# A change to a kernel

A Trainium2 kernel in Tile. Each change is traced through the code before it is run; then its result is given, and at the end why.

## The inputs

From the reference program:

~~~python
D_MODEL = 1024
BATCH = 1
SEQ = 512
DEPTH = 2
GRID_W = 64
CTX_LEN = 256
N_MIXERS = 3
N_HEADS = 16
N_KV_HEADS = 4
HEAD_DIM = 64
Q_PER_KV = N_HEADS // N_KV_HEADS
WINDOW = 128
ATTN_BLOCK = 128
ATTN_SCALE = HEAD_DIM ** -0.5
ROPE_BASE = 10000.0
ROPE_FREQS = HEAD_DIM // 4
CHUNK = 128
GMLP_WIDTH = D_MODEL
GMLP_GROUPS = 8
GMLP_GROUP_DIM = GMLP_WIDTH // GMLP_GROUPS
CONV_WIDTH = 3
N_EXPERTS = 16
N_EXPERT_GROUPS = 4
EXPERTS_PER_GROUP = N_EXPERTS // N_EXPERT_GROUPS
TOP_K = 2
D_EXPERT = 512
MOE_BLOCK = 128
ALPHA = (2 * DEPTH) ** 0.25
BETA = (8 * DEPTH) ** -0.25
LN_EPS = 1e-5
kernel_name = "hybrid_dit_interleaved_moe"
_drawn_inputs = setup_inputs
def setup_inputs(seed: int = 0) -> dict:
    key = jax.random.key(seed)
    keys = jax.random.split(key, 32)
    kgen = (keys[i] for i in range(32))
    D = D_MODEL
    def nrm(shape, scale):
        return jax.random.normal(next(kgen), shape, jnp.float32) * scale
    n_a = len(range(0, DEPTH, N_MIXERS))
    n_b = len(range(1, DEPTH, N_MIXERS))
    n_c = len(range(2, DEPTH, N_MIXERS))
    qkv_width = (N_HEADS + 2 * N_KV_HEADS) * HEAD_DIM
    return {
        "x": nrm((BATCH, SEQ, D), 1.0),
        "c": nrm((BATCH, D), 1.0),
        "ctx": nrm((BATCH, CTX_LEN, D), 1.0),
        "c_ctx": nrm((D,), 1.0),
        "w_mod": nrm((DEPTH, D, 6 * D), 0.5 * D ** -0.5),
        "b_mod": nrm((DEPTH, 6 * D), 0.02),
        "ln1_g": 1.0 + nrm((DEPTH, D), 0.02),
        "ln1_b": nrm((DEPTH, D), 0.02),
        "ln2_g": 1.0 + nrm((DEPTH, D), 0.02),
        "ln2_b": nrm((DEPTH, D), 0.02),
        "router_w": nrm((D, N_EXPERTS), D ** -0.5),
        "router_bias": nrm((N_EXPERTS,), 0.01),
        "moe_w1": nrm((DEPTH, N_EXPERTS, D, D_EXPERT), D ** -0.5),
        "moe_w3": nrm((DEPTH, N_EXPERTS, D, D_EXPERT), D ** -0.5),
        "moe_w2": nrm((DEPTH, N_EXPERTS, D_EXPERT, D), BETA * D_EXPERT ** -0.5),
        "a_w_qkv": nrm((n_a, D, qkv_width), D ** -0.5),
        "a_w_o": nrm((n_a, N_HEADS * HEAD_DIM, D), BETA * (N_HEADS * HEAD_DIM) ** -0.5),
        "a_sink": nrm((n_a, N_HEADS), 0.5),
        "b_w_in": nrm((n_b, D, 2 * GMLP_WIDTH), D ** -0.5),
        "b_b_in": nrm((n_b, 2 * GMLP_WIDTH), 0.02),
        "b_ln_g": 1.0 + nrm((n_b, GMLP_WIDTH), 0.02),
        "b_ln_b": nrm((n_b, GMLP_WIDTH), 0.02),
        "b_w_s": nrm((n_b, GMLP_GROUPS, CHUNK, CHUNK), 0.5 * CHUNK ** -0.5),
        "b_b_s": 1.0 + nrm((n_b, CHUNK, GMLP_GROUPS), 0.02),
        "b_w_out": nrm((n_b, GMLP_WIDTH, D), BETA * GMLP_WIDTH ** -0.5),
        "c_w_in": nrm((n_c, D, 3 * D), D ** -0.5),
        "c_w_conv": nrm((n_c, CONV_WIDTH, D), CONV_WIDTH ** -0.5),
        "c_w_out": nrm((n_c, D, D), BETA * D ** -0.5),
    }
def setup_inputs(seed=0):
    import zlib
    import numpy as np
    out = dict(_drawn_inputs(seed))
    spreads = {}
    factors = {'ctx': 5.907,
     'b_mod': 3.123,
     'a_sink': 64.0,
     'b_b_in': 8.0,
     'b_ln_g': 64.0,
     'b_ln_b': 64.0,
     'b_b_s': 38.935,
     'router_bias': 2.708}
    for name, (base, spread) in spreads.items():
        noise = np.random.default_rng([zlib.crc32(name.encode()), seed]).standard_normal(out[name].shape)
        drawn = base * np.exp(spread * noise) if base else spread * noise
        out[name] = jnp.asarray(drawn.astype(out[name].dtype))
    for name, factor in factors.items():
        out[name] = (out[name] * factor).astype(out[name].dtype)
    return out
~~~

## The kernel

This version passes the check below. Parts that the changes do not touch are left out, as marked.

~~~python
import math
from contextlib import ExitStack, contextmanager
import concourse.bass as bass
import concourse.tile as tile
from concourse import mybir
from concourse._compat import with_exitstack
F32 = mybir.dt.float32
F32R = mybir.dt.float32r
BF = mybir.dt.bfloat16
I32 = mybir.dt.int32
AF = mybir.ActivationFunctionType
OP = mybir.AluOpType
AX = mybir.AxisListType
ALPHA = 4.0 ** 0.25
EPS = 1e-5
D = 1024
T = 512
NT = 4
E = 16
NEG = -1.0e30
OOB = 16384.0
NS, NP, NU = 28, 12, 8
LOOK = 25
VIS = ([(-1, 128), (-1, 128), (0, 128), (1, 128), (6, 64), (7, 64), (2, 128), (3, 128), (8, 64), (9, 64), (4, 128),
# ... lines 25 to 27 left out
NOV = 10
NR = E - 2
def units_of(l):
    r, row = [], NOV * 128
    for v, (_, cap) in enumerate(VIS[l]):
        for o in range(0, cap, 128):
            r.append((v, o, min(128, cap - o), row))
            row += r[-1][2]
    return r, row
UNITS = [units_of(l)[0] for l in range(2)]
ZR = [units_of(l)[1] - 128 for l in range(2)]
C_ID, C_COS, C_SIN, C_T16, C_PAIR, C_MISC, C_CAP, C_KEEP = 0, 128, 384, 640, 896, 912, 944, 1072
C_MP, C_MN, C_IOTA, C_TRI, C_SEL, C_SELX, C_END = 1072, 1200, 1328, 1456, 1584, 1712, 1840
def make_consts():
# ... lines 42 to 53 left out
    sgn = np.tile(np.concatenate([-np.ones(16), np.ones(16)]), 2)[None, :]
# ... lines 55 to 79 left out
def hybrid_kernel(ctx: ExitStack, tc: tile.TileContext, A, out):
    nc = tc.nc
    V, SC, PE, GP, SP = nc.vector, nc.scalar, nc.tensor, nc.gpsimd, nc.sync
    cst = ctx.enter_context(tc.tile_pool(name="cst", bufs=1))
    S = ctx.enter_context(tc.tile_pool(name="s", bufs=NS))
    XP = ctx.enter_context(tc.tile_pool(name="xp", bufs=6))
    sm = ctx.enter_context(tc.tile_pool(name="sm", bufs=1))
    ps = ctx.enter_context(tc.tile_pool(name="ps", bufs=2, space=bass.MemoryType.PSUM))
    dr = ctx.enter_context(tc.tile_pool(name="dr", bufs=1, space=bass.MemoryType.DRAM))
    pass
    uid = [0]
    def nid():
        uid[0] += 1
        return uid[0]
    def slot(shape, dt=F32, nm="s"):
        return S.tile(shape, dt, name=f"{nm}{nid()}", tag="s")
    def xslot(shape, dt=F32, nm="x"):
        return XP.tile(shape, dt, name=f"{nm}{nid()}", tag="x")
    def pslot():
        return PP[0].tile([128, 640], F32, name=f"P{nid()}", tag="P")
    def hslot(shape, dt=F32, nm="h"):
        return PP[0].tile(shape, dt, name=f"{nm}{nid()}", tag="h")
    def uslot(shape, dt=F32, nm="u"):
        return PP[0].tile(shape, dt, name=f"{nm}{nid()}", tag="u")
    def psA():
        return ps.tile([128, 1024], F32, name=f"pa{nid()}", tag="A", bufs=2)
    def psB():
        return ps.tile([128, 512], F32, name=f"pb{nid()}", tag="B", bufs=2)
    def psT(dt=F32):
        return ps.tile([128, 512], dt, name=f"pt{nid()}", tag="T", bufs=2)
    def small(shape, dt=F32, nm="m", bufs=2):
        return sm.tile(shape, dt, name=f"{nm}_{nid()}", tag=nm, bufs=bufs)
    def tt2(shape, dt=F32, nm="t"):
        return sm.tile(shape, dt, name=f"{nm}_{nid()}", tag="t2", bufs=9)
# ... lines 114 to 118 left out
    for j in range(48):
        pieces += [("mt", 1, j)]
        if 20 <= j < 20 + 2 * NOV and j % 2:
            pieces += [("zero", (j - 20) // 2)]
    pieces += [("wo", j) for j in range(8)]
    def moe_pieces(l):
        r, us = [], UNITS[l]
        def use(v, js):
            r.extend(p for p in [("moe", l, v, j) for j in js] if p not in r)
        for i, (v, o, n, row) in enumerate(us):
            use(v, range(8))
            if i:
                use(us[i - 1][0], range(8, 12))
            if i == 1:
                use(v, range(8, 12))
        use(us[-1][0], range(8, 12))
        return r
# ... lines 136 to 140 left out
    KSPLIT = ("qkv", "wo", "winv", "winu", "wout")
    raws, pairs, wdma = {}, {}, [None]
    issued, nsplit = [0], [0]
    LS, LR = [4], [8]
    limit = [pos["moe", 0, 2, 0]]
    regs = {}
    def issue(n):
        while issued[0] < min(n, limit[0]):
# ... lines 149 to 154 left out
            if p[0] == "zero":
                with tc.issue_after(wdma[0].ins):
                    SP.dma_start(ydr[p[1] * 128:(p[1] + 1) * 128, :].rearrange("p (a b) -> p a b", b=128),
                                 zero[:, None, :].to_broadcast([128, D // 128, 128]))
# ... lines 159 to 166 left out
            issued[0] += 1
    why = "an expert's number, and a count of blocks that the number of tokens bounds"
    def fetch(l, r, j, t):
        if (l, r) not in regs:
            regs[l, r] = nc.values_load(RT[l]["int"][0:1, r:r + 1], engines=[mybir.EngineType.SP], min_val=0,
                                        max_val=E - 1, skip_runtime_bounds_check_because=why)
        SP.dma_start(t, A["moe"][l, bass.ds(regs[l, r], 1), j].rearrange("a p n -> (a p) n"))
    def split(src):
        hi = slot([128, 1024], F32R, "wh")
        lo = slot([128, 1024], F32R, "wl")
        SC.copy(hi, src)
        V.tensor_sub(lo, src, hi.bitcast(F32))
        return hi, lo
    def ensure_split(n):
        while nsplit[0] < min(n, limit[0]):
            p = pieces[nsplit[0]]
            if p[0] not in KSPLIT:
                if p[0] == "zero":
                    issue(nsplit[0] + 1)
                elif nsplit[0] not in used:
                    return
            else:
                issue(nsplit[0] + 1)
                pairs[p] = split(raws[p])
            nsplit[0] += 1
    used = set()
    def raw(*p):
        i = pos[p]
        used.add(i)
        issue(i + 1)
        return raws[p]
    def hl(*p):
        ensure_split(pos[p] + 1)
        return pairs[p]
    def adv(*p):
        i = pos[p]
        issue(i + 1 + LR[0])
        ensure_split(i + 1 + LS[0])
        issue(i + 1 + LS[0] + LR[0])
    zero = cst.tile([128, 128], F32, name="zero")
    GP.memset(zero, 0.0)
    cols = cst.tile([128, 328], F32, name="cols")
    SP.dma_start(cols, A["cols"])
# ... lines 210 to 217 left out
    cc = cst.tile([128, C_KEEP], F32, name="cc")
    SP.dma_start(cc, A["consts"][:, :C_KEEP])
    issue(10)
    sinkv = cst.tile([128, 16], F32, name="sinkv")
    SP.dma_start(sinkv, A["sink"].to_broadcast([128, 16]))
    rb = cst.tile([128, 16], F32, name="rb")
    SP.dma_start(rb, A["rbias"].to_broadcast([128, 16]))
    onesf = cst.tile([128, 128], F32, name="onesf")
    GP.memset(onesf, 1.0)
    idf = cc[:, C_ID:C_ID + 128]
    cs = cst.tile([128, 8, 32], F32, name="cs")
    SC.activation(cs[:, :, 0:16], cvec[:, 0:8, None].to_broadcast([128, 8, 16]), AF.Silu)
    SC.activation(cs[:, :, 16:32], cvec[:, 8:16, None].to_broadcast([128, 8, 16]), AF.Silu)
    sel2 = cst.tile([128, 2], F32R, name="sel2")
    V.tensor_copy(sel2[:, 0:1], ct[:, C_SEL - C_KEEP:C_SEL - C_KEEP + 1])
    V.tensor_copy(sel2[:, 1:2], ct[:, C_SELX - C_KEEP:C_SELX - C_KEEP + 1])
    idr = cst.tile([128, 128], F32R, name="idr")
    V.tensor_copy(idr, idf)
    idb = cst.tile([128, 128], BF, name="idb")
    V.tensor_copy(idb, idf)
    mk = cst.tile([128, 2, 128], BF, name="mk")
    V.tensor_copy(mk.rearrange("p a b -> p (a b)"), ct[:, C_MP - C_KEEP:C_MP - C_KEEP + 256])
    iotab = cst.tile([128, 128], BF, name="iotab")
    V.tensor_copy(iotab, ct[:, C_IOTA - C_KEEP:C_IOTA - C_KEEP + 128])
    trib = cst.tile([128, 128], BF, name="trib")
    V.tensor_copy(trib, ct[:, C_TRI - C_KEEP:C_TRI - C_KEEP + 128])
    onesb = cst.tile([128, 128], BF, name="onesb")
    V.memset(onesb, 1.0)
    selr = cst.tile([128, 128], F32R, name="selr")
    V.tensor_copy(selr, ct[:, C_SEL - C_KEEP:C_SEL - C_KEEP + 128])
    nsink = cst.tile([128, 16], F32, name="nsink")
    V.tensor_scalar(nsink, sinkv, -1.0, None, op0=OP.mult)
    aux = cst.tile([128, 4, 4], BF, name="aux")
    GP.memset(aux, 0.0)
    V.tensor_copy(aux[:, :, 0], cc[:, C_MISC:C_MISC + 1].to_broadcast([128, 4]))
    V.tensor_copy(aux[:, :, 1], cc[:, C_MISC + 1:C_MISC + 5])
    GP.memset(aux[:, :, 2], 1.0)
    mdr = dr.tile([8, D], F32, name="mdr")
    hdr = dr.tile([T, D], F32, name="hdr")
    ydr = dr.tile([max(ZR) + 1, D], F32, name="ydr")
    for z in ZR:
        SP.dma_start(ydr[z:z + 1, :].rearrange("o (a b) -> (o a) b", b=128), zero[0:8, :])
    mcol = cst.tile([128, 16, 2], F32, name="mcol")
    mv = [cst.tile([128, 48], F32, name=f"mv{l}") for l in range(2)]
# ... lines 262 to 290 left out
    def gemt(l, j):
# ... lines 292 to 294 left out
        else:
            GP.tensor_mul(w, w, srow[0])
            SC.activation(w, w, AF.Identity, accum_out=mv[l][:, j:j + 1])
        adv("mt", l, j)
# ... lines 299 to 311 left out
    def load_row(ap, nm="row", alloc=slot, q=SC):
        t = alloc([128, D], F32, nm)
        q.dma_start(t, ap.to_broadcast([128, D]))
        return t
# ... lines 316 to 322 left out
    def hsplit(src, hi, lo, k, col, n):
        g, b = mcol[:, 8 + k, col:col + 1], mcol[:, k, col:col + 1]
        tmp = tt2([128, 512], F32, "ht")[:, :n]
        V.tensor_scalar(tmp, src, g, b, op0=OP.mult, op1=OP.add)
        SC.activation(hi, src, AF.Identity, bias=b, scale=g)
        V.tensor_sub(lo, tmp, hi.bitcast(F32))
    cT, hT = {}, {}
    att = ExitStack()
    PP = [att.enter_context(tc.tile_pool(name="ph", bufs=8))]
# ... lines 332 to 347 left out
    def proj(p, h, i, w, c):
        r = slice(i * 128, (i + 1) * 128)
        for j in range(4):
            wh, wl = hl(w, 4 * c + j)
            for kk in range(2):
                k = 2 * j + kk
                hh, hlo = h[k]
                o = slice(kk * 512, kk * 512 + 512)
                PE.matmul(p, hh[:, r], wh[:, o], start=(k == 0), stop=False)
                PE.matmul(p, hh[:, r], wl[:, o], start=False, stop=False)
                PE.matmul(p, hlo[:, r], wh[:, o], start=False, stop=(k == 7))
    def rope(p, t, nh):
        n = nh * 64
        t1 = tt2([128, 512], F32, "rp1")[:, :n]
        t2 = tt2([128, 512], F32, "rp2")[:, :n]
# ... lines 363 to 379 left out
    def flush():
        while todo:
            todo.pop(0)()
# ... lines 383 to 396 left out
        V.tensor_tensor(kl, kv_, kh.bitcast(F32), op=OP.subtract)
        def tail():
            for s, src in ((0, kh), (1, kl)):
                pt = psT(F32R)
                for g in range(4):
                    PE.transpose(pt[:, g * 128:(g + 1) * 128], src[:, g].rearrange("p a d -> p (a d)"), idr)
                pv = pt.bitcast(F32).rearrange("p (g n) -> p g n", g=4)
                cp = SC.copy if s == 0 else V.tensor_copy
                if i < 4:
                    for b in range(2):
                        cp(kT[s][b][:, :, i * 128:(i + 1) * 128], pv[:, 2 * b:2 * b + 2])
                else:
                    cp(kTc[s][:, :, (i - 4) * 128:(i - 3) * 128], pv)
# ... lines 410 to 414 left out
    def gem(n):
        for _ in range(n):
            if nmod[0] < 96:
                gemt(nmod[0] // 48, nmod[0] % 48)
                nmod[0] += 1
# ... lines 420 to 431 left out
        def tail():
            for s in range(2):
                pt = psT(F32R)
                for h in range(4):
                    PE.transpose(pt[:, h * 128:(h + 1) * 128], qbs[s][:, h].rearrange("p a d -> p (a d)"), idr)
                (SC.copy if s == 0 else V.tensor_copy)(qT[c, t][:, s * 4:s * 4 + 4, :],
                                                       pt.bitcast(F32).rearrange("p (g n) -> p g n", g=4))
# ... lines 439 to 445 left out
    OT = {}
    LR[0] = 6
    def att_unit(t, p, prev):
# ... lines 449 to 452 left out
        P = {}
# ... lines 454 to 482 left out
    def att_pv(t, p, P, kbs, es):
        po = psB()
        dg = [tt2([128, 4, 128], F32, "dg") for _ in range(2)]
        for a in range(2):
            GP.tensor_tensor(dg[a], idf[:, None, :].to_broadcast([128, 4, 128]),
                             es[:, a * 4:a * 4 + 4, None].to_broadcast([128, 4, 128]), op=OP.mult)
        nb = len(kbs)
        late = []
        for i, kb in enumerate(kbs):
# ... lines 492 to 499 left out
            def mm(i=i, kb=kb, tl=tl):
                for a in range(2):
                    g = 2 * p + a
                    PE.matmul(po[a * 64:(a + 1) * 64, :], Vt[kb // 3][:, kb % 3, g * 64:(g + 1) * 64], tl[:, a, :],
                              start=(i == 0), stop=(i == nb - 1), skip_group_check=True)
            if late:
                late.pop()()
# ... lines 507 to 520 left out
    PP[0] = att.enter_context(tc.tile_pool(name="pp", bufs=NP))
# ... lines 522 to 531 left out
    PP[0] = ctx.enter_context(tc.tile_pool(name="pu", bufs=NU))
    def ln_stats(z, w):
        st = small([128, 2, 6], F32, w + "st")
        for i in range(2):
            V.bn_stats(st[:, i, :], z[:, i * 512:(i + 1) * 512])
        return ln_rstd(st, w)
    def ln_rstd(st, w):
        mv = small([128, 2], F32, w + "mv")
        V.bn_aggr(mv, st)
        v = small([128, 3], F32, w + "nv")
        V.tensor_scalar(v[:, 0:1], mv[:, 1:2], EPS, None, op0=OP.add)
        y = newton([v[:, i:i + 1] for i in range(3)], w)
        nmr = small([128, 1], F32, w + "nm")
        V.scalar_tensor_tensor(nmr, mv[:, 0:1], -1.0, y, op0=OP.mult, op1=OP.mult)
        return y, nmr
    @contextmanager
    def in_order(*engines):
        traced = nc.cur_bb.bb.instructions
        n = len(traced)
        yield
        before = {}
        for i in traced[n:]:
            for e in engines:
                if i.engine == e.engine:
                    if e in before:
                        tc.add_manual_dep(i, before[e].name, mybir.DependencyInfo(
                            mybir.DependencyClass.NoSync, mybir.DependencyReason.DATA), reason="order")
                    before[e] = i
    def last_norm(l, X, py, gf):
        R = RT[l]
# ... lines 562 to 568 left out
        def rows(t, u, y):
            for n in range(2):
                PE.matmul(o[t][n], R["oT"][n * 64:n * 64 + 64, u, t * 128:(t + 1) * 128], y[n * 64:n * 64 + 64, :],
                          start=(u == 0), stop=(u == 1))
        for t in range(4):
            rows(t, 0, R["yp"])
        def add(t, n):
            ns = slice(n * 512, n * 512 + 512)
            V.scalar_tensor_tensor(X[t][:, ns], o[t][n], 1.0, X[t][:, ns], op0=OP.mult, op1=OP.add,
                                   accum_out=s[:, t, n:n + 1])
        def mean(t):
            V.tensor_scalar(nmu[:, t:t + 1], s[:, t, 0:1], s[:, t, 1:2], -1.0 / D, op0=OP.add, op1=OP.mult)
            for n in range(2):
                j = tt2([128, 512], F32, "sq")
                SC.activation(j, X[t][:, n * 512:n * 512 + 512], AF.Square, bias=nmu[:, t:t + 1],
                              accum_out=q[:, t, n:n + 1])
        def var(t):
            w = v[t // 2][:, 0, t % 2:t % 2 + 1]
            V.tensor_scalar(w, q[:, t, 0:1], q[:, t, 1:2], 1.0 / D, op0=OP.add, op1=OP.mult)
            V.tensor_scalar(w, w, EPS, None, op0=OP.add)
        def norm(i):
            var(2 * i)
            var(2 * i + 1)
            y = newton([v[i][:, k] for k in range(3)], "x", 2)
            nmr = small([128, 2], F32, "xm")
            V.tensor_mul(nmr, nmu[:, 2 * i:2 * i + 2], y)
            return y, nmr
        with in_order(PE, V, SC):
            V.scalar_tensor_tensor(ys, py, R["gs"][:, 1:2], gf, op0=OP.mult, op1=OP.mult)
            for t in range(4):
                rows(t, 1, ys)
# ... lines 600 to 608 left out
        V.tensor_scalar(yi, v[0].bitcast(I32), 1, None, op0=OP.arith_shift_right)
        V.tensor_scalar(v[1], v[0], 0.25, None, op0=OP.mult)
        V.tensor_scalar(yi, yi, -1, 0x5F3759DF, op0=OP.mult, op1=OP.add)
        V.tensor_scalar(v[2], v[0], 0.0625, None, op0=OP.mult)
# ... lines 613 to 622 left out
    RT = {}
    NG = [ZR[l] // 128 + 1 - NOV for l in range(2)]
    def ln1_rows(l):
        ga = load_row(mdr[l * 4:l * 4 + 1, :], alloc=uslot)
        G = load_row(mdr[l * 4 + 2:l * 4 + 3, :], alloc=uslot)
        B = load_row(mdr[l * 4 + 1:l * 4 + 2, :], alloc=uslot)
        g1 = load_row(A["ln1_g"][l:l + 1, :], alloc=uslot)
        b1 = load_row(A["ln1_b"][l:l + 1, :], alloc=uslot)
        t = uslot([128, D], F32, "row")
        GP.tensor_mul(t, G, b1)
        GP.tensor_add(B, B, t)
        V.tensor_mul(G, G, g1)
        SC.mul(g1, g1, ALPHA)
        SC.mul(b1, b1, ALPHA)
        gc = small([128, 8], F32, "gc", 1)
        bc = small([128, 8], F32, "bc", 1)
# ... lines 639 to 649 left out
        R = {}
# ... lines 651 to 654 left out
        V.tensor_copy(R["be"], q[:, 0:16])
# ... lines 656 to 659 left out
        RT[l] = R
        return ga, g1, b1, G, B
    def out_half(l, name, n, lh, x, ga, t, lg):
        p = psA()[:, 0:512]
# ... lines 664 to 675 left out
        def logits():
            pt = psT()
            for k in range(4):
                PE.transpose(pt[:, k * 128:(k + 1) * 128], x[:, n * 512 + k * 128:n * 512 + (k + 1) * 128], idf)
            zt = tt2([128, 512], F32, "zt")
            SC.copy(zt, pt)
            for k in range(4):
                PE.matmul(lg[:, t * 16:(t + 1) * 16], zt[:, k * 128:(k + 1) * 128], RT[l]["rwg"][:, n * 4 + k, :],
                          start=(t + n + k == 0), stop=(n + k == 4), skip_group_check=True)
        return logits
    def route(l, s):
        R = RT[l]
# ... lines 688 to 691 left out
        def order(v, n, r, a, b):
            vj = v[:, :, None, :].to_broadcast([128, n, 4, 4])
            vi = v[:, :, :, None].to_broadcast([128, n, 4, 4])
            V.tensor_tensor(a, vj, vi, op=OP.is_equal)
            V.tensor_tensor(a, a, pair[:, None, :, :].to_broadcast([128, n, 4, 4]), op=OP.mult)
            V.tensor_tensor(b, vj, vi, op=OP.is_gt)
            V.tensor_add(a, a, b)
            V.tensor_reduce(r, a, axis=AX.X, op=OP.add)
# ... lines 700 to 702 left out
        V.scalar_tensor_tensor(w2, rank, 1.5, ss, op0=OP.is_lt, op1=OP.mult)
        gs = small([128, 4, 4], F32, "rgs", 1)
        V.tensor_reduce(gs.rearrange("p t g -> p (t g)"), w2, axis=AX.X, op=OP.add)
        rg = small([128, 4, 4], F32, "rrg", 1)
        order(gs, 4, rg, tt2([128, 4, 4, 4], F32, "ra"), tt2([128, 4, 4, 4], F32, "rb"))
        win = small([128, 16], F32, "rwn", 1)
        V.tensor_scalar(win, rg.rearrange("p t g -> p (t g)"), 0.5, None, op0=OP.is_lt)
        sel = R["sel"].rearrange("p t (g e) -> p (t g) e", g=4)
        V.scalar_tensor_tensor(sel, rank, 1.5, win[:, :, None].to_broadcast([128, 16, 4]), op0=OP.is_lt, op1=OP.mult)
        pp = psB()[:, 0:64]
        for t in range(4):
            o = pp[:, t * 16:(t + 1) * 16]
            PE.matmul(o, trib, R["sel"][:, t, :], start=(t == 0), stop=(t == 0), skip_group_check=True)
            for a in range(t):
                PE.matmul(o, onesb, R["sel"][:, a, :], start=False, stop=(a == t - 1), skip_group_check=True)
        key = R["key"].rearrange("p t e -> p (t e)")
        V.scalar_tensor_tensor(key, pp, 1.0, R["sel"].rearrange("p t e -> p (t e)"), op0=OP.add, op1=OP.mult)
        V.tensor_scalar(key, key, -1.0, None, op0=OP.add)
    def plan(l):
        R = RT[l]
        iota = cc[:, C_MISC + 8:C_MISC + 8 + NR]
        pp = psB()[:, :16]
        for t in range(4):
            PE.matmul(pp, onesb, R["sel"][:, t, :], start=(t == 0), stop=(t == 3))
        cu = small([128, NR], F32, "pcu", 1)
        V.scalar_tensor_tensor(cu, pp[:, 2:], 16.0, iota, op0=OP.mult, op1=OP.subtract)
        a = tt2([128, NR, NR], F32, "pa")
        V.tensor_tensor(a, cu[:, None, :].to_broadcast([128, NR, NR]), cu[:, :, None].to_broadcast([128, NR, NR]),
                        op=OP.is_gt)
        rk = small([128, NR], F32, "prk", 1)
        V.tensor_reduce(rk, a, axis=AX.X, op=OP.add)
        pm = R["pm"] = small([128, NR, NR], F32, "ppm", 1)
        V.tensor_tensor(pm, rk[:, None, :].to_broadcast([128, NR, NR]), iota[:, :, None].to_broadcast([128, NR, NR]),
                        op=OP.is_equal)
        q = tt2([128, NR, NR], F32, "pq")
        V.tensor_tensor(q, pm, cc[:, None, C_MISC + 10:C_MISC + 10 + NR].to_broadcast([128, NR, NR]), op=OP.mult)
        eb = small([128, NR], F32, "peb", 1)
        V.tensor_reduce(eb, q, axis=AX.X, op=OP.add)
        R["int"] = small([128, NR + 1], I32, "pint", 1)
        V.tensor_copy(R["int"][:, 0:NR], eb)
        con = cc[:, C_CAP + 64 * l:C_CAP + 64 * l + 32].rearrange("p (a e) -> p a e", a=2)
        cb = R["cb"] = small([128, 2, 16], F32, "pcb", 1)
        V.tensor_copy(cb[:, :, 0:2], con[:, :, 0:2])
        q = tt2([128, 2, NR, NR], F32, "pq")
        V.tensor_tensor(q, pm.rearrange("p r e -> p e r")[:, None].to_broadcast([128, 2, NR, NR]),
                        con[:, :, None, 2:].to_broadcast([128, 2, NR, NR]), op=OP.mult)
        V.tensor_reduce(cb[:, :, 2:], q, axis=AX.X, op=OP.add)
        ov = small([128, 16], F32, "pov", 1)
        V.tensor_tensor(ov, pp, cb[:, 0, :], op=OP.subtract)
        nb = R["nb"] = small([128, 16], F32, "pnb", 1)
        V.tensor_scalar(nb, ov, 0.5, None, op0=OP.is_gt)
        for lim in (128.5, 256.5):
            V.scalar_tensor_tensor(nb, ov, lim, nb, op0=OP.is_gt, op1=OP.add)
        no = small([128, 1], F32, "pno", 1)
        V.tensor_reduce(no, nb, axis=AX.X, op=OP.add)
        V.tensor_copy(R["int"][:, NR:], no)
        R["n"] = nc.values_load(R["int"][0:1, NR:], min_val=0, max_val=NOV, skip_runtime_bounds_check_because=why)
        def places():
            kr = R["kr"] = small([128, 4, 16], F32, "pkr", 1)
            V.tensor_copy(kr[:, :, 0:2], R["key"][:, :, 0:2])
            for i in range(2):
                ts = slice(2 * i, 2 * i + 2)
                q = tt2([128, 2, NR, NR], F32, "pq")
                V.tensor_tensor(q, R["key"][:, ts, None, 2:].to_broadcast([128, 2, NR, NR]),
                                pm[:, None].to_broadcast([128, 2, NR, NR]), op=OP.mult)
                V.tensor_reduce(kr[:, ts, 2:], q, axis=AX.X, op=OP.add)
        def rows():
            def al(x):
                return x[:, None, :].to_broadcast([128, 4, 16])
            cum = R["cum"] = small([128, 16], F32, "pcm", 1)
            q = tt2([128, 16, 16], F32, "pq")
            V.tensor_tensor(q, cc[:, C_T16:C_T16 + 256].rearrange("p (a b) -> p a b", a=16),
                            nb[:, None, :].to_broadcast([128, 16, 16]), op=OP.mult)
            V.tensor_reduce(cum, q, axis=AX.X, op=OP.add)
            dl = small([128, 16], F32, "pdl", 1)
            V.tensor_sub(dl, cum, nb)
            V.scalar_tensor_tensor(dl, dl, 128.0, cb[:, 0, :], op0=OP.mult, op1=OP.subtract)
            V.tensor_sub(dl, dl, cb[:, 1, :])
            m = small([128, 4, 16], F32, "pm", 1)
            V.tensor_tensor(m, R["key"], al(cb[:, 0, :]), op=OP.is_ge)
            V.tensor_tensor(m, m, al(dl), op=OP.mult)
            Q = small([128, 4, 16], F32, "pQ", 1)
            V.tensor_tensor(Q, R["key"], al(cb[:, 1, :]), op=OP.add)
            V.tensor_add(Q, Q, m)
            V.scalar_tensor_tensor(Q, Q, 4096.0, R["sel"], op0=OP.add, op1=OP.mult)
            ab = small([128, 2, 4], F32, "pab", 1)
            V.tensor_reduce(ab[:, 0, :], Q, axis=AX.X, op=OP.max)
            V.tensor_reduce(ab[:, 1, :], Q, axis=AX.X, op=OP.add)
            V.tensor_sub(ab[:, 1, :], ab[:, 1, :], ab[:, 0, :])
            is_a = R["isa"] = small([128, 4, 16], F32, "pia", 1)
            V.tensor_tensor(is_a, Q, ab[:, 0, :, None].to_broadcast([128, 4, 16]), op=OP.is_equal)
            V.tensor_scalar(ab, ab, -4096.0, None, op0=OP.add)
            mv_ = small([128, 2, 4], F32, "pmv", 1)
            V.tensor_scalar(mv_, ab, ZR[l] - 0.5, None, op0=OP.is_lt)
            V.scalar_tensor_tensor(mv_, ab, -float(ZR[l]), mv_, op0=OP.add, op1=OP.mult)
            R["row"] = small([128, 2, 4], I32, "prow", 1)
            V.tensor_scalar(R["row"], mv_, float(ZR[l]), None, op0=OP.add)
        def gates():
            s, g, is_a = R["s"], R["gw"], R["isa"]
            den = small([128, 4], F32, "rdn", 1)
            V.tensor_mul(g, s, R["sel"])
            V.tensor_reduce(den, g, axis=AX.X, op=OP.add)
            V.reciprocal(den, den)
            V.tensor_tensor(g, g, den[:, :, None].to_broadcast([128, 4, 16]), op=OP.mult)
            R["g"] = small([128, 2, 4], F32, "pg", 1)
            V.tensor_mul(is_a, is_a, g)
            V.tensor_reduce(R["g"][:, 0, :], is_a, axis=AX.X, op=OP.add)
            V.tensor_sub(is_a, g, is_a)
            V.tensor_reduce(R["g"][:, 1, :], is_a, axis=AX.X, op=OP.add)
            R["gl"] = small([128, 2, 4], F32, "pgl", 1)
            for u in range(2):
                q = tt2([128, 4, NR], F32, "pq")
                r = VIS[l][u - 2][0]
                V.tensor_tensor(q, g[:, :, 2:], pm[:, None, r, :].to_broadcast([128, 4, NR]), op=OP.mult)
                V.tensor_reduce(R["gl"][:, u, :], q, axis=AX.X, op=OP.add)
        return places, rows, gates
    def tokens(gi, hot, n):
        p = psB()
        for i in range(n):
            for t in range(4):
                oh = small([128, 128], BF, "oh", 6)
                hot(oh, i, t)
                PE.matmul(p[:, i * 4:i * 4 + 4], oh, aux[:, t, :], start=(i == 0 and t == 0), stop=(t == 3),
                          skip_group_check=True)
        r = small([128, NOV, 4], F32, "sr")[:, :n]
        V.tensor_copy(r.rearrange("p a b -> p (a b)"), p[:, :n * 4])
        ix = small([128, NOV], F32, "six")[:, :n]
        iv = small([128, NOV], F32, "siv")[:, :n]
        V.scalar_tensor_tensor(ix, r[:, :, 1], 128.0, r[:, :, 0], op0=OP.mult, op1=OP.add)
        V.tensor_scalar(iv, r[:, :, 2], -OOB, OOB, op0=OP.mult, op1=OP.add)
        V.tensor_add(gi, ix, iv)
    def slots(l, g0, g1):
        R = RT[l]
        def hot(oh, i, t):
            for v, o, n, row in UNITS[l]:
                c = row - (NOV + g0 + i) * 128
                if 0 <= c < 128:
                    k = R["key"][:, t, v:v + 1] if v < 2 else R["kr"][:, t, VIS[l][v][0] + 2:VIS[l][v][0] + 3]
                    V.tensor_scalar(oh[:, c:c + n], iotab[:, :n], k, -float(o), op0=OP.subtract, op1=OP.is_equal)
        tokens(R["gi"][:, g0:g1], hot, g1 - g0)
    last = [None]
    def gather(gi, xg=None):
        if xg is None:
            xg = uslot([128, D], F32, "xg")
        GP.memset(xg, 0.0)
        last[0] = GP.indirect_dma_start(out=xg, out_offset=None, in_=hdr,
                                        in_offset=bass.IndirectOffsetOnAxis(ap=gi, axis=0),
                                        bounds_check=T - 1, oob_is_err=False)
        return xg
    def to_xT(xg, xt=None):
        xt = xt or uslot([128, 8, 128], F32, "xt")
        for a in range(2):
            pt = psT()
            for k in range(4):
                c = (a * 4 + k) * 128
                PE.transpose(pt[:, k * 128:(k + 1) * 128], xg[:, c:c + 128], idf)
            (SC.copy if a else V.tensor_copy)(xt[:, a * 4:a * 4 + 4, :], pt.rearrange("p (k n) -> p k n", k=4))
        return xt
    def gemm1(n, xt, c, get, adv):
        p = psA() if n == 128 else psB()
        for k in range(8):
            w = get(k)
            for h in range(2):
                o = p[:, h * 512:h * 512 + 512] if n == 128 else p[h * 64:h * 64 + 64, :]
                PE.matmul(o.rearrange("p (m c) -> p m c", m=2), xt[:, k, c:c + n],
                          w.rearrange("p (m h c) -> p h m c", m=2, h=2)[:, h], start=(k == 0), stop=(k == 7),
                          skip_group_check=True)
            adv()
        return p
    def glu(n, p):
        m = n // 64
        s = tt2([128, m, 256], F32, "si")
        pv = p.rearrange("p (h c) -> p h c", h=m)
        SC.activation(s, pv[:, :, :256], AF.Silu)
        V.tensor_mul(s, s, pv[:, :, 256:])
        return s
    def to_hT(n, s):
        pt = psT()
        m = n // 32
        sv = s.rearrange("p h c -> p (h c)")
        for k in range(m):
            PE.transpose(pt[:, k * 128:(k + 1) * 128], sv[:, k * 128:(k + 1) * 128], idf)
        hh = tt2([128, m * 128], F32, "hh")
        SC.copy(hh, pt[:, :m * 128])
        if n == 128:
            return [hh[:, f * 128:(f + 1) * 128] for f in range(4)]
        return [hh[:, f % 2 * 128 + f // 2 * 64:f % 2 * 128 + f // 2 * 64 + 64] for f in range(4)]
    def gemm2(n, ht, get, adv):
        py = psA() if n == 128 else psB()
        for f in range(4):
            w = get(8 + f)
            for h in range(2):
                o = py[:, h * 512:h * 512 + 512] if n == 128 else py[h * 64:h * 64 + 64, :]
                PE.matmul(o, ht[f], w[:, h * 512:h * 512 + 512], start=(f == 0), stop=(f == 3), skip_group_check=True)
            adv()
        return py
    def store(n, row, py, gf, ys=None):
        ys = ys or uslot([128, n * 8], F32, "ys")
        V.tensor_mul(ys, py, gf[n])
        if n == 128:
            GP.dma_start(ydr[row:row + 128, :], ys)
        else:
            for h in range(2):
                GP.dma_start(ydr[row:row + 64, h * 512:h * 512 + 512], ys[h * 64:h * 64 + 64, :])
    def last_slots(l):
        R = RT[l]
        R["oT"] = slot([128, 2, 512], F32, "oT")
        R["gs"] = small([128, 2], F32, "gs", 1)
        q = psB()
        for u in range(2):
            pt = psT()
            k = VIS[l][u - 2][0] + 2
            for t in range(4):
                oh = small([128, 2, 64], F32, "ohf", 2)
                V.tensor_scalar(oh, iotab[:, None, 0:64].to_broadcast([128, 2, 64]), R["kr"][:, t, k:k + 1], None,
                                op0=OP.is_equal)
                oh = oh.rearrange("p a b -> p (a b)")
                PE.transpose(pt[:, t * 128:(t + 1) * 128], oh, idf)
                PE.matmul(q[:, u:u + 1], oh, R["gl"][:, u, t:t + 1], start=(u + t == 0), stop=(t == 3),
                          skip_group_check=True)
            SC.copy(R["oT"][:, u, :], pt)
        V.tensor_copy(R["gs"], q[:, 0:2])
    def collect(l, a, alloc):
        R = RT[l]
        for t in range(4):
            R["y", t, a] = alloc([128, D], F32, "y")
            GP.indirect_dma_start(out=R["y", t, a], out_offset=None, in_=ydr[:ZR[l] + 1, :],
                                  in_offset=bass.IndirectOffsetOnAxis(ap=R["row"][:, a, t:t + 1], axis=0),
                                  bounds_check=ZR[l], oob_is_err=False)
    def combine(l, a, X):
        R = RT[l]
        for t in range(4):
            V.scalar_tensor_tensor(X[t], R["y", t, a], R["g"][:, a, t:t + 1], X[t], op0=OP.mult, op1=OP.add)
    def moe(l, rest, X):
        R = RT[l]
        gfr = mdr[l * 4 + 3:l * 4 + 4, :]
        gf = {128: load_row(gfr, alloc=xslot), 64: xslot([128, 512], F32, "gfh")}
        for h in range(2):
            SC.dma_start(gf[64][h * 64:h * 64 + 64, :], gfr[:, h * 512:h * 512 + 512].to_broadcast([64, 512]))
        xg = {}
        for g in range(2):
            slots(l, g, g + 1)
            xg[g] = gather(R["gi"][:, g:g + 1])
        places, rows, gates = plan(l)
        with tc.issue_after(last[0].ins):
            rest(0, 2)
        more(l, gf)
        first = pos["moe", l, 0, 0]
        limit[0] = len(pieces) if l else pos["winu", 0]
        done = [0]
        units = UNITS[l]
        n = len(units)
        xt = {0: to_xT(xg[0])}
        pend = None
        def stage(i):
            v = units[i][0]
            lastuse = i + 1 == n or units[i + 1][0] != v
            def adv():
                if lastuse:
                    done[0] += 1
                    issue(first + done[0] + LOOK)
            return lambda j: raw("moe", l, v, j), adv
        def fin():
            i, ht = pend
            py = gemm2(units[i][2], ht, *stage(i))
            if i < n - 2:
                store(units[i][2], units[i][3], py, gf)
            elif i == n - 2:
                R["yp"] = slot([128, 512], F32, "ys")
                V.scalar_tensor_tensor(R["yp"], py, R["gs"][:, 0:1], gf[64], op0=OP.mult, op1=OP.mult)
            return py
        for i, (v, o, m, row) in enumerate(units):
            g, c = row // 128 - NOV, row % 128
            p = gemm1(m, xt[g], c, *stage(i))
            s = glu(m, p)
            if i == 0:
                places()
                slots(l, 2, 4)
                rows()
            if c == 0 and g + 2 < NG[l]:
                xg[g + 2] = gather(R["gi"][:, g + 2:g + 3])
                if i == 0:
                    with tc.issue_after(last[0].ins):
                        rest(2, 4)
            if c + m == 128 and g + 1 < NG[l]:
                xt[g + 1] = to_xT(xg[g + 1])
                if i and g + 3 < NG[l]:
                    slots(l, g + 3, g + 4)
            if i == n // 2:
                gates()
            if i == n - 4:
                last_slots(l)
            if pend:
                fin()
            if i == n - 2:
                collect(l, 1, uslot)
                collect(l, 0, slot)
            if i == n - 1:
                combine(l, 1, X)
            pend = (i, to_hT(m, s))
        py = fin()
        combine(l, 0, X)
        limit[0] = len(pieces) if l else pos["moe", 1, 2, 0]
        return py, gf[64]
    def more(l, gf):
        R = RT[l]
        n, nb, cb = R["n"], R["nb"], R["cb"]
        ys = uslot([128, D], F32, "ys")
        xg = uslot([128, D], F32, "xg")
        xt = uslot([128, 8, 128], F32, "xt")
        pre = [slot([128, 1024], F32, "over") for _ in range(3)]
        e16 = cc[:, C_MISC + 8:C_MISC + 8 + NOV]
        cum, sh = small([128, 16], F32, "oc", 1), [128, NOV, 16]
        one, eo = small(sh, F32, "oo", 1), small([128, NOV], F32, "oe", 1)
        ko, off = small([128, 4, NOV], F32, "ok", 1), small([128, 16], F32, "of", 1)
        oi, oj = small([128, NOV], I32, "oi", 1), small([128, NOV], I32, "oj", 1)
        def lists():
            q = tt2([128, 16, 16], F32, "pq")
            V.tensor_tensor(q, cc[:, C_T16:C_T16 + 256].rearrange("p (a b) -> p a b", a=16),
                            nb[:, None, :].to_broadcast([128, 16, 16]), op=OP.mult)
            V.tensor_reduce(cum, q, axis=AX.X, op=OP.add)
            q = tt2(sh, F32, "pq")
            V.tensor_tensor(q, cum[:, None, :].to_broadcast(sh), e16[:, :, None].to_broadcast(sh), op=OP.is_le)
            V.tensor_reduce(eo, q, axis=AX.X, op=OP.add)
            V.tensor_scalar(eo, eo, 15.0, None, op0=OP.min)
            V.tensor_copy(oi, eo)
            V.tensor_tensor(one, eo[:, :, None].to_broadcast(sh),
                            cc[:, None, C_MISC + 8:C_MISC + 24].to_broadcast(sh), op=OP.is_equal)
            V.tensor_sub(off, cum, nb)
            V.scalar_tensor_tensor(off, off, -128.0, cb[:, 0, :], op0=OP.mult, op1=OP.add)
            q = tt2(sh, F32, "pq")
            V.tensor_tensor(q, one, off[:, None, :].to_broadcast(sh), op=OP.mult)
            V.tensor_reduce(eo, q, axis=AX.X, op=OP.add)
            V.scalar_tensor_tensor(eo, e16, 128.0, eo, op0=OP.mult, op1=OP.add)
            for t in range(4):
                q = tt2(sh, F32, "pq")
                V.tensor_tensor(q, one, R["key"][:, t, None, :].to_broadcast(sh), op=OP.mult)
                V.tensor_reduce(ko[:, t, :], q, axis=AX.X, op=OP.add)
            V.tensor_tensor(ko, ko, eo[:, None, :].to_broadcast([128, 4, NOV]), op=OP.subtract)
            def hot(oh, i, t):
                V.tensor_scalar(oh, iotab, ko[:, t, i:i + 1], None, op0=OP.is_equal)
            tokens(oj, hot, NOV)
        def block(i):
            gather(oj[:, i:i + 1], xg)
            e = nc.values_load(oi[0:1, i:i + 1], engines=[mybir.EngineType.SP], min_val=0, max_val=E - 1,
                               skip_runtime_bounds_check_because=why)
            src = A["moe"][l, bass.ds(e, 1)].rearrange("a j p n -> (a j) p n")
            def get(j):
                SP.dma_start(pre[j % 3], src[j])
                return pre[j % 3]
            to_xT(xg, xt)
            s = glu(128, gemm1(128, xt, 0, get, lambda: None))
            py = gemm2(128, to_hT(128, s), get, lambda: None)
            store(128, i * 128, py, gf, ys)
        with tc.If(n > 0):
            lists()
            block(0)
            for i in range(1, NOV):
                with tc.If(n > i):
                    block(i)
    def mix_out(l, name, X, lh):
        ga, g1, b1, G, B = ln1_rows(l)
        for j in range(8):
            hl(name, j)
        LS[0], LR[0] = 0, 8
        s = small([128, 4, 16], F32, "rs", 1)
        lg = psB()[:, 0:64]
        st = small([128, 4, 2, 6], F32, "ast", 1)
        for n in range(2):
            for t in range(4):
                f = out_half(l, name, n, lh, X[t], ga, t, lg)
                V.bn_stats(st[:, t, n, :], X[t][:, n * 512:(n + 1) * 512])
                f()
                if n:
                    x = X[t]
                    rstd, nmr = ln_rstd(st[:, t], "a")
                    def sig(t=t, rstd=rstd, nmr=nmr):
                        R = RT[l]
                        u = small([128, 16], F32, "ru")
                        V.scalar_tensor_tensor(u, R["se"], nmr, R["be"], op0=OP.mult, op1=OP.add)
                        V.scalar_tensor_tensor(u, lg[:, t * 16:(t + 1) * 16], rstd, u, op0=OP.mult, op1=OP.add)
                        SC.activation(s[:, t, :], u, AF.Sigmoid)
                    sig()
                    SC.activation(x, x, AF.Identity, bias=nmr, scale=rstd)
                    def to_h(t=t, x=x):
                        h = uslot([128, D], F32, "h")
                        for ns in [slice(0, 1024)] if t < 3 else [slice(0, 512), slice(512, 1024)]:
                            V.tensor_mul(h[:, ns], x[:, ns], G[:, ns])
                            (V if t == 3 else GP).tensor_add(h[:, ns], h[:, ns], B[:, ns])
                        SC.dma_start(hdr[t * 128:(t + 1) * 128, :], h)
                    if t < 3:
                        to_h()
            adv(name, 4 * n + 3)
        issue(pos["moe", l, 2, 0])
        RT[l]["s"] = s
        route(l, s)
        to_h()
        def rest(t0, t1):
            for t in range(t0, t1):
                GP.tensor_mul(X[t], X[t], g1)
                GP.tensor_add(X[t], X[t], b1)
        return rest
    X0 = [xslot([128, D], F32, "x") for _ in range(4)]
    for t in range(4):
        SC.dma_start(X0[t], A["x"][t])
    rest = mix_out(0, "wo", X0, lambda t, c, s: OT[t, c // 4][:, s, (c % 4) * 128:(c % 4 + 1) * 128])
    py, gf = moe(0, rest, X0)
    binv = load_row(A["binv"], alloc=uslot)
    X = X0
    lg2 = load_row(A["ln2_g"][0:1, :], alloc=uslot)
    lb2 = load_row(A["ln2_b"][0:1, :], alloc=uslot)
    for j in range(4):
        hl("winv", j)
    gc = small([128, 8], F32, "gc2", 1)
    bc = small([128, 8], F32, "bc2", 1)
    V.tensor_mul(gc, mv[1][:, 8:16], lncol[:, 0, 2, :])
    V.tensor_mul(bc, mv[1][:, 8:16], lncol[:, 0, 3, :])
    V.tensor_add(bc, bc, mv[1][:, 0:8])
    gT = [(slot([128, 2, 512], F32R, "gh"), slot([128, 2, 512], F32R, "gl")) for _ in range(4)]
    gk = {k: (gT[k // 2][0][:, k % 2, :], gT[k // 2][1][:, k % 2, :]) for k in range(8)}
    vv = [slot([128, D], F32, "v") for t in range(4)]
    def pre(t):
        x = X[t]
        ts = slice(t * 128, (t + 1) * 128)
        for a in range(2):
            pt = psT()
            for k in range(4):
                c = (a * 4 + k) * 128
                PE.transpose(pt[:, k * 128:(k + 1) * 128], x[:, c:c + 128], idf)
            tmp = tt2([128, 512], F32, "ht")
            for k in range(4):
                kk = a * 4 + k
                o, i = tmp[:, k * 128:(k + 1) * 128], pt[:, k * 128:(k + 1) * 128]
                if k > 3:
                    SC.activation(o, i, AF.Identity, bias=bc[:, kk:kk + 1], scale=gc[:, kk:kk + 1])
                else:
                    V.tensor_scalar(o, i, gc[:, kk:kk + 1], bc[:, kk:kk + 1], op0=OP.mult, op1=OP.add)
            for b in range(2):
                hi, lo = gT[a * 2 + b]
                tv = tmp[:, b * 256:(b + 1) * 256].rearrange("p (k n) -> p k n", k=2)
                SC.copy(hi[:, :, ts], tv)
                f = V.tensor_sub(lo[:, :, ts], tv, hi[:, :, ts].bitcast(F32))
        GP.tensor_mul(x, x, lg2)
        GP.tensor_add(x, x, lb2)
        return f
    def vhalf(t, n):
        ns = slice(n * 512, n * 512 + 512)
        p = psB()
        proj(p, gk, t, "winv", n)
        v = vv[t][:, ns]
        V.tensor_add(v, p, binv[:, ns])
        SC.activation(v, v, AF.Gelu_apprx_tanh)
    def vnorm(t):
        v = vv[t]
        rstd, nmr = ln_stats(v, "c")
        SC.activation(v, v, AF.Identity, bias=nmr, scale=rstd)
    for t, (y, nmr) in zip((0, 2), last_norm(0, X, py, gf)):
        for i in range(2):
            SC.activation(X[t + i], X[t + i], AF.Identity, bias=nmr[:, i:i + 1], scale=y[:, i:i + 1])
    with in_order(V, SC):
        pre(0)
        pre(1)
# ... lines 1165 to 1188 left out
    for f in range(8):
# ... lines 1190 to 1211 left out
        gated.append(gp)
    rest = mix_out(1, "wout", X, lambda t, c, s: gated[c][:, s, t * 128:(t + 1) * 128])
    py, gf = moe(1, rest, X)
    g2 = load_row(A["ln2_g"][1:2, :])
    b2 = load_row(A["ln2_b"][1:2, :])
    for t, (y, nmr) in zip((0, 2), last_norm(1, X, py, gf)):
        for i in range(2):
            x = X[t + i]
            SC.activation(x, x, AF.Identity, bias=nmr[:, i:i + 1], scale=y[:, i:i + 1])
            V.tensor_mul(x, x, g2)
            (GP if t == 0 else V).tensor_add(x, x, b2)
            SP.dma_start(out[0, (t + i) * 128:(t + i + 1) * 128, :], x)
def host_arrays(inputs):
# ... lines 1225 to 1263 left out
def kernel(**inputs):
    import concourse.bacc as _bacc
    from concourse.bass_utils import run_bass_kernel_spmd as _run
    nc = _bacc.Bacc("TRN2", target_bir_lowering=False, num_devices=1)
    arrays = host_arrays(inputs)
    A = {k: nc.dram_tensor("in_" + k, a.shape, mybir.dt.from_np(a.dtype), kind="ExternalInput").ap()
         for k, a in arrays.items()}
    out = nc.dram_tensor("out_x", (1, T, D), F32, kind="ExternalOutput").ap()
    with tile.TileContext(nc, schedule_with_timeline_sim=True) as tc:
        hybrid_kernel(tc, A, out)
    r = _run(nc, [{"in_" + k: a for k, a in arrays.items()}], core_ids=[0])
    return r.results[0]["out_x"]
~~~

## The check

Each version is built for the chip and then run in the instruction-level simulator with its race detector on. The run must end, and the outputs must be finite and agree with the reference within bounds. A version can fail by a data race, a semaphore race, a deadlock, NaN or inf, wrong values, a read of memory that it has not written, or a refusal by the build. The simulator fills memory that was never written with NaN and refuses most reads of bytes that still belong to an earlier tile. Tile gives a tile its slot at its first write; tiles of one tag take their slots in the order in which the code first writes them, while other ready work may be reordered; a deadlock over slots is found when the kernel is built.

## Change 1, to the kernel above

~~~diff
--- before.py
+++ after.py
@@ -756,7 +756,6 @@
         no = small([128, 1], F32, "pno", 1)
         V.tensor_reduce(no, nb, axis=AX.X, op=OP.add)
         V.tensor_copy(R["int"][:, NR:], no)
-        R["n"] = nc.values_load(R["int"][0:1, NR:], min_val=0, max_val=NOV, skip_runtime_bounds_check_because=why)
         def places():
             kr = R["kr"] = small([128, 4, 16], F32, "pkr", 1)
             V.tensor_copy(kr[:, :, 0:2], R["key"][:, :, 0:2])
@@ -944,9 +943,7 @@
             slots(l, g, g + 1)
             xg[g] = gather(R["gi"][:, g:g + 1])
         places, rows, gates = plan(l)
-        with tc.issue_after(last[0].ins):
-            rest(0, 2)
-        more(l, gf)
+        rest(0, 4)
         first = pos["moe", l, 0, 0]
         limit[0] = len(pieces) if l else pos["winu", 0]
         done = [0]
@@ -981,9 +978,6 @@
                 rows()
             if c == 0 and g + 2 < NG[l]:
                 xg[g + 2] = gather(R["gi"][:, g + 2:g + 3])
-                if i == 0:
-                    with tc.issue_after(last[0].ins):
-                        rest(2, 4)
             if c + m == 128 and g + 1 < NG[l]:
                 xt[g + 1] = to_xT(xg[g + 1])
                 if i and g + 3 < NG[l]:
@@ -1000,13 +994,16 @@
             if i == n - 1:
                 combine(l, 1, X)
             pend = (i, to_hT(m, s))
+            if i == 3:
+                more(l, gf)
         py = fin()
         combine(l, 0, X)
         limit[0] = len(pieces) if l else pos["moe", 1, 2, 0]
         return py, gf[64]
     def more(l, gf):
         R = RT[l]
-        n, nb, cb = R["n"], R["nb"], R["cb"]
+        nb, cb = R["nb"], R["cb"]
+        n = nc.values_load(R["int"][0:1, NR:], min_val=0, max_val=NOV, skip_runtime_bounds_check_because=why)
         ys = uslot([128, D], F32, "ys")
         xg = uslot([128, D], F32, "xg")
         xt = uslot([128, 8, 128], F32, "xt")
@@ -1099,8 +1096,8 @@
         to_h()
         def rest(t0, t1):
             for t in range(t0, t1):
-                GP.tensor_mul(X[t], X[t], g1)
-                GP.tensor_add(X[t], X[t], b1)
+                V.tensor_mul(X[t], X[t], g1)
+                V.tensor_add(X[t], X[t], b1)
         return rest
     X0 = [xslot([128, D], F32, "x") for _ in range(4)]
     for t in range(4):
~~~

### Trace

1. The diff, in order.
 - `plan`: the load of `R["n"]` from `R["int"][0:1, NR:]` goes.
 - `moe`, before the units: `rest(0, 2)` under `issue_after` becomes a plain `rest(0, 4)`, and `more(l, gf)` goes.
 - `moe`, unit 0: `rest(2, 4)` under `issue_after` goes.
 - `moe`, end of the loop body: `if i == 3: more(l, gf)`, after `pend` is set. It touches tags "u" (8), "s" (28), "t2" (9), PSUM tags A/B/T, and `ydr` rows 0 to 1279.
 - `more`: `n` now comes from a load at its head.
 - `rest`: multiply and add go from GpSimd to VectorE, on `X[t]`, `g1`, `b1`.

2. Is `R["n"]` read anywhere else? The only printed reader was `n, nb, cb = R["n"], ...`, now replaced. Inside `more`, `n` feeds `tc.If(n > 0)` and `tc.If(n > i)`; `why` and `NR` belong to enclosing scopes. The source is written by `V.tensor_copy(R["int"][:, NR:], no)` in `plan`, which runs before the loop. Tag "pint" has one buffer and one allocation per layer, so the bytes hold at unit 3. Closed by that copy.

3. Are the VectorE forms of `rest` legal, and do they see the right X? Operands are `[128, 1024]` fp32 SBUF tiles, and `V.tensor_mul(G, G, g1)` has the same kind. All start at partition 0, so the two-input quadrant hazard that the Trainium skill's VectorE page describes does not arise. X must be normalised first (`SC.activation(x, x, AF.Identity, ...)`) and copied to `hdr` first; `to_h` reads x and is traced in `mix_out`, before `rest`. Later readers are `combine` at i = n-1 and after `fin`. Tracked dependencies on X[t] order all of these. `issue_after` carried only NoSync edges, so no wait is lost with it. The arithmetic is the same, once for each t in 0..3.

4. Does moving `rest` strand `g1` or `b1` in tag "u"? Their last readers are now before unit 0, so they are released earlier. Before, they stayed through `more`. Pressure falls there.

5. Count tag "u" by hand, assuming full blocks for units 0 to 3, whose printed capacities are all 128 for layer 0. The start makes xg0, xg1, xt0. Trip 0 makes xg2, xt1. Trip 1 makes xg3, xt2, then `fin` stores unit 0 through a `ys`. Trip 2 makes xg4, xt3, `ys` of unit 1. Trip 3 makes xg5, xt4, `ys` of unit 2. Afterwards xg5 and xt4 are still needed, and `ys` until its DMA ends. `more` adds xg, xt, ys: six of eight. No tile needed by `more` waits for a reader traced after it.

6. Tag "s" is the serious place. Can the three `pre` tiles get slots? They are first written by `get(j)` inside the If, after the weights prefetched by then. The allocation inside `issue` is left out; the printed constants suggest one "s" slot a piece. Through i = 3 the uses are gemm1 of units 0..3, 4×8 = 32, and gemm2 of units 0..2, 3×4 = 12. `done` is 44, if each v is one unit, as capacities of at most 128 give. The last call is `issue(first + 44 + 25)`, so pieces 0..68 are issued.

7. Are the 44 used pieces the first 44 in piece order? `moe_pieces` gives v0 0-7, v1 0-7, v0 8-11, v1 8-11, v2 0-7, v3 0-7, v2 8-11: 8+8+4+4+8+8+4 = 44. Exactly the used set, so 25 pieces are held across `more`, and 25 + 3 = 28 = NS. There is no slack: a further "s" tile live then would make a cycle, since the 25 are read only after the If.

8. Who else holds "s" there? The printed allocators are `split` pairs, `load_row` by default, `oT`, `yp`, `collect(l, 0, slot)`, `gh`/`gl` and `v`. `oT` comes at n-4, `yp` and `collect` later still; the two x rows of `gf` use `xslot`. The wo pairs and layer 1's `gh`, `gl`, `v` have their last readers before the units. `ensure_split` returns at an unused "moe" piece, so no winv pair is made early. The lines left out of `ln1_rows`, `route` and `out_half` cannot be counted. On the printed lines 28 fits in 28.

9. Could the tile held across the If in "t2" jam? `pend` keeps `hh` of unit 3, one of nine. Inside `more`, `lists` and `glu`/`to_hT` use a few short-lived tiles whose readers follow at once. Slots come from a free pool, so a held one is skipped. PSUM: gemm1's p was consumed by `glu`, unit 2's py by `store`, and each `pt` by its copy; none stays pending across the If.

10. Do the values `more` reads still hold after `places` and `rows`? `nb` and `cb` are only read there. `rows` writes `cum`, `dl`, `m`, `Q` under "pcm", "pdl", "pm", "pQ"; `more` uses "oc", "of", "oo", "oe", "ok". `R["pm"]` lives under "ppm", so `m` does not strike it. `key` is only read. `oi` and `oj` are written by `lists` before `block` loads or gathers through them.

11. DRAM order. `more` writes `ydr` rows i*128, below 1280; ordinary stores write rows from 1280 up. `collect` reads at i = n-2, after i = 3 with the capacities printed. The zero fills were issued long before. Tile tracks these accesses and waits for completion, so moving `more` leaves writes before gathers.

12. Registers: `regs[l, r]` may now be loaded on SP before the If and used after it. The load lies in code that runs whichever way the If goes, and `more` calls no `issue`, so no cached register is first loaded inside a branch. The number live at once is about three, plus n.

13. Forecast: no reader loses its writer and no wait disappears. The riskiest new access is the first `SP.dma_start(pre[j % 3], src[j])`, which needs the last three "s" slots; `LOOK` = 25 and `done` = 44 close it at exactly 28. A hidden "s" tile would turn it into a deadlock at build, the leading alternative. The change is expected to pass.

Verdict before the run: it passes the check (chance of passing: 80 in 100).

### Result

The version deadlocked.

~~~text
DeadlockException: Deadlock detected!
Tile pcb_1704_7596 (needed by I-7597, InstTensorCopy from kernel.py::745) is waiting for a slot of tag 'pcb' of pool 'sm' (bufs=1); all of that tag's slots are held by pcb_792_3498.
Tile row1676_7522 (needed by I-7523, InstDMACopy from kernel.py::314) is waiting for a slot of tag 'x' of pool 'xp' (bufs=6); all of that tag's slots are held by gfh765_3426, row764_3424, x639_2832, x640_2833, x641_2834, x642_2835.
Tile ohf_1294_5670 (needed by I-5671, InstTensorScalarPtr from kernel.py::916) is waiting for a slot of tag 'ohf' of pool 'sm' (bufs=2); all of that tag's slots are held by ohf_1292_5662, ohf_1293_5666.
Tile pq_944_4006 (needed by I-4005, BassTileConditionalBlock from kernel.py::1054) is waiting for a slot of tag 't2' of pool 'sm' (bufs=9); only 1 of that tag's slots is held (by hh_930_3983), but this control-flow block can't start until as many are free as its body uses.
If the tiles on a line above must be live at the same time, raise bufs= for their tag or give some of them another tag.
  line 1269, in kernel: with tile.TileContext(nc, schedule_with_timeline_sim=True) as tc:
~~~

## Trying a fix

The fourth Tile line names the root: the conditional block at 1054, `tc.If(n > 0)` in `more`, waits for "t2" slots although only `hh_930_3983` holds one of nine. Its body draws "t2" seven times in `lists` and twice in each of ten blocks, so it evidently needs all nine free. `to_hT(m, s)` of unit 3 fills `hh`; its reader, `gemm2`, is traced after `if i == 3: more(l, gf)` and writes a PSUM tile of tag A, whose slots go in code order, after the block's own tiles of that tag, so block and reader wait on each other. That placement set it off. The `pcb`, `x` and `ohf` lines name tiles behind the block. With the body's tiles and the nine slots as they are, the repair must leave no "t2" tile across it. Calling `more` before `to_hT` would leave glu's `s`; another tag costs space. Finishing unit 3 first uses printed code and keeps `more` late.

~~~diff
--- before.py
+++ after.py
@@ -996,4 +996,6 @@
             pend = (i, to_hT(m, s))
             if i == 3:
+                fin()
+                pend = None
                 more(l, gf)
         py = fin()
~~~

`gemm2` of unit 3 now reads `hh` before the block, so all nine "t2" slots can come free; trip 4 skips `fin`. In layer 0 `done` becomes 48 and 73 pieces are issued, so 25 stay held and `pre` takes the last three of 28. Tag "u" holds `xg`, `xt` and passing `ys` tiles. The main risk is an unprinted "s" tile, or layer 1's left-out units, showing a second deadlock; the printed counts favour passing. Chance of passing: 82 in 100.

The patched version passed the check.

The run confirms that with `fin()` and `pend = None` before `more(l, gf)` the build and the check pass; it was not run on a chip. It does not show how many `t2` slots the block asks for. That one "s" slot goes to each piece rests on lines left out. The patch cures the fault for the check. It places unit 3's `gemm2` before the block, where it used to follow unit 4's `gemm1`.

## Why change 1 failed

The deciding rule is the message's own: a control-flow block cannot start until as many slots of a tag are free as its body uses. Without nested blocks the count already reaches `bufs`: seven `t2` tiles in `lists()` and two in `block(0)`. In the passing kernel `more` was called before unit 0, so no `hh` was live across it.

On a chip. The build stops while the instructions are being ordered, so no program exists and nothing reaches a chip.

The trace in hindsight. Step 9 went wrong. It asked whether "t2" could jam, then closed with "a few short-lived tiles whose readers follow at once" and "a held one is skipped". It assumed that the block could start with one slot held and recycle the others, as straight-line code does, and never counted the block's tiles, although it had unit 3's `hh` held. A block scheduled as one unit cannot wait in the middle for a reader traced after it.

Step 13 named tag "s" as the place of a possible deadlock. The message has no line for "s". The patched version leaves `pre` and `LOOK` as they were and calls `more` with, by the same count, 25 pieces still held in layer 0, so the tight count of steps 6 and 7 was not the fault. Step 13's claim of a pass falls with step 9.

To carry over. When a `tc.If` block is moved to where tiles are live across it, count for each tag the tiles that its body uses, those made before it such as `pre` included, up to `bufs` (`tokens` makes forty `oh` tiles on six slots in versions that pass), add the other live tiles whose readers are traced after the block, and compare the sum with `bufs`.
